# A change to a kernel

A Trainium2 kernel in Tile for eight cores. Each change is traced through the code before it is run; then its result is given, and at the end why.

## The inputs

From the reference program:

~~~python
D_MODEL = 1024
BATCH = 1
SEQ = 512
DEPTH = 1
HEAD_DIM = 64
SWA_HEADS = 8
SWA_KV_HEADS = 2
SWA_GROUP = SWA_HEADS // SWA_KV_HEADS
WINDOW = 128
DIFF_HEADS = 4
DIFF_VDIM = 2 * HEAD_DIM
BLOCK = 128
D_FF = 2816
CONV_WIDTH = 3
RMS_EPS = 1e-6
NEG_INF = -1e30
SWA_Q = SWA_HEADS * HEAD_DIM
SWA_KV = SWA_KV_HEADS * HEAD_DIM
DIFF_QK = DIFF_HEADS * 2 * HEAD_DIM
DIFF_V = DIFF_HEADS * DIFF_VDIM
IN_COLS = SWA_Q + 2 * SWA_KV + 2 * DIFF_QK + DIFF_V + 2 * D_MODEL
kernel_name = "hybrid_swa_sink_diffattn_alibi_convffn_adaln"
_drawn_inputs = setup_float32
def setup_float32(seed: int = 0) -> dict:
    key = jax.random.key(0)
    ks = jax.random.split(key, 20)
    nrm = lambda k, shape, s: jax.random.normal(k, shape, jnp.float32) * s
    D = D_MODEL
    return {
        "x": nrm(ks[0], (BATCH, SEQ, D), 1.0),
        "c": nrm(ks[1], (BATCH, D), 1.0),
        "w_ada": nrm(ks[2], (DEPTH, D, 6 * D), 0.5 * D ** -0.5),
        "b_ada": nrm(ks[3], (DEPTH, 6 * D), 0.02),
        "norm1_g": 1.0 + nrm(ks[4], (DEPTH, D), 0.02),
        "w_in": nrm(ks[5], (DEPTH, D, IN_COLS), D ** -0.5),
        "swa_sinks": nrm(ks[6], (DEPTH, SWA_HEADS), 1.0),
        "diff_lambda": nrm(ks[7], (DEPTH, 4, HEAD_DIM), 0.1),
        "diff_subln_g": 1.0 + nrm(ks[8], (DEPTH, DIFF_VDIM), 0.02),
        "w_branch_swa": nrm(ks[9], (DEPTH, SWA_Q, D), SWA_Q ** -0.5),
        "w_branch_diff": nrm(ks[10], (DEPTH, DIFF_V, D), DIFF_V ** -0.5),
        "w_out": nrm(ks[11], (DEPTH, D, D), D ** -0.5),
        "norm2_g": 1.0 + nrm(ks[12], (DEPTH, D), 0.02),
        "w_up": nrm(ks[13], (DEPTH, D, 2 * D_FF), D ** -0.5),
        "conv_w": nrm(ks[14], (DEPTH, CONV_WIDTH, D_FF), CONV_WIDTH ** -0.5),
        "conv_b": nrm(ks[15], (DEPTH, D_FF), 0.02),
        "w_down": nrm(ks[16], (DEPTH, D_FF, D), D_FF ** -0.5),
        "final_g": 1.0 + nrm(ks[17], (D,), 0.02),
    }
def setup_float32(seed=0):
    import zlib
    import numpy as np
    out = dict(_drawn_inputs(seed))
    spreads = {}
    factors = {'norm1_g': 8.0,
     'swa_sinks': 100.505,
     'diff_lambda': 3.973,
     'diff_subln_g': 27.309,
     'norm2_g': 8.0,
     'conv_b': 22.233,
     'final_g': 24.826}
    for name, (base, spread) in spreads.items():
        noise = np.random.default_rng([zlib.crc32(name.encode()), seed]).standard_normal(out[name].shape)
        drawn = base * np.exp(spread * noise) if base else spread * noise
        out[name] = __import__('jax').numpy.asarray(drawn.astype(out[name].dtype))
    for name, factor in factors.items():
        out[name] = (out[name] * factor).astype(out[name].dtype)
    return out
def setup_inputs():
    return {k: jnp.asarray(v).astype(jnp.bfloat16) for k, v in setup_float32(0).items()}
~~~

## The kernel

This version passes the check below.

~~~python
import ml_dtypes
import numpy as np
from concourse import mybir, bass
import concourse.tile as tile
BF = mybir.dt.bfloat16
F16 = mybir.dt.float16
F32 = mybir.dt.float32
ALU = mybir.AluOpType
ACTF = mybir.ActivationFunctionType
GROUPS = [list(range(8))]
EPS = 1e-6
ALL8 = ("core_a", "core_b", "hbm")
def input_shard_spec():
    return {
        "c": (None, ALL8),
        "w_ada": (None, ALL8, None),
        "norm2_g": (None, ALL8),
        "final_g": (ALL8,),
        "swa_sinks": (None, ("core_b", "hbm")),
        "w_branch_swa": (None, None, ALL8),
        "w_branch_diff": (None, None, ALL8),
        "w_out": (None, None, ALL8),
        "w_down": (None, None, ALL8),
    }
def _neg_bias_tables():
    q = np.arange(128)[:, None]
    swa = np.zeros((8, 128, 2, 384), np.float32)
    dif = np.zeros((8, 128, 512), np.float32)
    for core in range(8):
        p, j = core % 4, core // 4
        delta = 128 * (1 + j) + q - np.arange(384)[None, :]
        for e in range(2):
            slope = 2.0 ** -(2 * p + e + 1)
            swa[core, :, e, :] = np.where((delta >= 0) & (delta < 128), slope * delta, 1e30)
        delta = 128 * (2 + j) + q - np.arange(512)[None, :]
        dif[core] = np.where(delta >= 0, 2.0 ** (-2.0 * (p + 1)) * (delta - 256), 1e30)
    return swa.astype(ml_dtypes.bfloat16), dif.astype(ml_dtypes.bfloat16)
def kernel(tc, ins, outs):
    nc = tc.nc
    swa_np, dif_np = _neg_bias_tables()
    swa_tab = nc.inline_tensor(swa_np.reshape(8, 128, 768), name="swa_tab")
    dif_tab = nc.inline_tensor(dif_np, name="dif_tab")
    id_tab = nc.inline_tensor(np.eye(128, dtype=np.float32), name="id_tab")
    out = outs[0][0]
    pid = nc.sync.partition_id()
    pid_v = nc.vector.partition_id()
    qoff = [nc.vector.snap((pid_v & 4) * 32 + 256 * h) for h in range(2)]
    doff = nc.vector.snap(pid_v * 128)
    pr = pid & 3
    kvg = (pid >> 1) & 1
    w_in = ins["w_in"][0]
    w_ada = ins["w_ada"][0]
    w_up = ins["w_up"][0].rearrange("(k p) c -> p k c", p=128)
    w_in_v = w_in.rearrange("(k p) c -> p k c", p=128)
    x = ins["x"][0]
    with (
        tc.sbuf_pool(name="sb", bufs=1) as sb,
        tc.sbuf_pool(name="wk", bufs=2) as wk,
        tc.psum_pool(name="mm", bufs=3) as pmm,
        tc.psum_pool(name="sc", bufs=3) as psc,
        tc.psum_pool(name="tr", bufs=2) as ptr,
    ):
        T = lambda shape, dt, name: sb.tile(shape, dt, name=name)
        g_mod = T([128, 8, 16], F32, "g_mod")
        g_att = [T([128, 8, 256], F16, f"g_att{i}") for i in range(2)]
        g_mrg = [T([128, 8, 256], F16, f"g_mrg{i}") for i in range(2)]
        g_x1 = [T([128, 8, 256], BF, f"g_x1{i}") for i in range(2)]
        g_xs = [T([128, 8, 2], F32, f"g_xs{i}") for i in range(2)]
        g_act = [[T([128, 8, 256], BF, f"g_act{i}{t}") for t in range(3)] for i in range(2)]
        g_fin = [T([128, 8, 256], BF, f"g_fin{i}") for i in range(2)]
        g_fs = [T([128, 8, 2], F32, f"g_fs{i}") for i in range(2)]
        g_modb = T([128, 8, 24], F32, "g_modb")
        g_modc = T([128, 8, 8], F32, "g_modc")
        shared = [g_mod, g_modb, g_modc, *g_att, *g_mrg, *g_x1, *g_xs, *g_act[0], *g_act[1], *g_fin, *g_fs]
        crow = T([1, 128], BF, "crow")
        rows = T([64, 128], BF, "rows")
        rows2 = T([2, 128], BF, "rows2")
        rowsb = T([4, 384], BF, "rowsb")
        xs = [T([128, 1024], BF, f"x{b}") for b in range(4)]
        wada1 = T([128, 2048], BF, "wada1")
        wada2 = T([128, 4096], BF, "wada2")
        wqa = T([128, 8, 128], BF, "wqa")
        wqd = T([128, 8, 128], BF, "wqd")
        wkd = T([128, 8, 128], BF, "wkd")
        wka = T([128, 8, 2, 64], BF, "wka")
        wv = T([128, 8, 192], BF, "wv")
        wg = T([128, 8, 2, 128], BF, "wg")
        nbs = T([128, 2, 384], BF, "nbs")
        nbd = T([128, 512], BF, "nbd")
        wba = T([128, 4, 128], BF, "wba")
        wbd = T([128, 4, 128], BF, "wbd")
        wo = T([128, 8, 128], BF, "wo")
        wup = T([128, 8, 2, 384], BF, "wup")
        wdn = T([128, 8, 3, 128], BF, "wdn")
        xown = T([128, 4, 128], BF, "xown")
        snk = T([128, 2], BF, "snk")
        lamr = T([128, 4, 64], BF, "lamr")
        fgb = T([128, 128], BF, "fgb")
        idf = T([128, 128], F32, "idf")
        order, queued = [], []
        def after(inst, dep, cls):
            tc.add_manual_dep(
                inst.ins, dep.ins.name, mybir.DependencyInfo(cls, mybir.DependencyReason.DATA), reason="dma pacing")
        def D(o, i, small=False, depth=3):
            inst = nc.sync.dma_start(o, i)
            if order:
                after(inst, order[-1], mybir.DependencyClass.NoSync)
            order.append(inst)
            if not small:
                if len(queued) >= depth:
                    after(inst, queued[-depth], mybir.DependencyClass.Sync)
                queued.append(inst)
            return inst
        DA = nc.scalar.dma_start
        nc.vector.memset(rows[:], 0.0)
        nc.vector.memset(wdn[:, 7, :, :], 0.0)
        ncol = T([128, 4], F32, "ncol")
        nc.vector.memset(ncol[:], -0.5)
        tjunk = T([128, 1], F32, "tjunk")
        nc.scalar.activation(tjunk[:], ncol[:, 0:1], ACTF.Exp)
        D(crow[:], ins["c"][:, :], True)
        D(wada1[:], w_ada[:, 0:2048])
        for b in range(2):
            D(xs[b][:], x[128 * b:128 * b + 128, :])
        DA(idf[:], id_tab[:, :])
        nc.gpsimd.dma_start(rows[0:48, :], ins["b_ada"][0].rearrange("(a b) -> a b", a=48))
        nc.gpsimd.dma_start(rows[48:56, :], ins["norm1_g"][0].rearrange("(a b) -> a b", a=8))
        def load_rest():
            D(wkd[:], w_in_v[:, :, bass.ds(pr * 128 + 1280, 128)])
            for b in range(2, 4):
                D(xs[b][:], x[128 * b:128 * b + 128, :])
            D(rows2[0:1, :], ins["norm2_g"][:, :], True)
            D(rows2[1:2, :], ins["diff_subln_g"][:, :], True)
            D(snk[:], ins["swa_sinks"][:, :].partition_broadcast(128).rearrange("p o c -> p (o c)"), True)
            D(lamr[:], ins["diff_lambda"][0].partition_broadcast(128), True)
            D(wqd[:], w_in_v[:, :, bass.ds(pr * 128 + 768, 128)])
            D(nbd[:], dif_tab[bass.ds(pid, 1), :, :].rearrange("o p c -> (o p) c"))
            D(wv[:, :, 64:192], w_in_v[:, :, bass.ds(pr * 128 + 1792, 128)])
            D(wka[:, :, 0, :], w_in_v[:, :, bass.ds(kvg * 64 + 512, 64)])
            D(wv[:, :, 0:64], w_in_v[:, :, bass.ds(kvg * 64 + 640, 64)])
            D(wqa[:], w_in_v[:, :, bass.ds(pr * 128, 128)])
            D(nbs[:].rearrange("p e c -> p (e c)"), swa_tab[bass.ds(pid, 1), :, :].rearrange("o p c -> (o p) c"))
            for g in range(2):
                D(wg[:, :, g, :], w_in_v[:, :, bass.ds(pid * 128 + 2304 + 1024 * g, 128)])
            D(wada2[:, 0:3072], w_ada[:, 2048:5120])
            D(wba[:], ins["w_branch_swa"][0].rearrange("(k p) c -> p k c", p=128))
            D(wbd[:], ins["w_branch_diff"][0].rearrange("(k p) c -> p k c", p=128))
            D(wo[:], ins["w_out"][0].rearrange("(k p) c -> p k c", p=128))
            uoff = nc.s_assert_within(nc.sync.snap(pid * 384 - (pid >> 2) * ((pid >> 1) & 1) * (pid & 1) * 256), 0, 2432)
            D(rowsb[0:3, :], ins["conv_w"][0][:, bass.ds(uoff, 384)], True)
            D(rowsb[3:4, :], ins["conv_b"][:, bass.ds(uoff, 384)], True)
            wupv = w_up.rearrange("p k (g c) -> p k g c", g=2)
            for g in range(2):
                for k in (0, 4):
                    D(wup[:, k:k + 4, g, :], wupv[:, k:k + 4, g, bass.ds(uoff, 384)], depth=2)
            D(wada2[:, 3072:4096], w_ada[:, 5120:6144], depth=2)
            wd = ins["w_down"][0]
            wdv = wd[0:2688, :].rearrange("(r p t) c -> p r (t c)", r=7, t=3)
            for r, n in ((0, 4), (4, 3)):
                D(wdn[:, r:r + n, :, :].rearrange("p r t c -> p r (t c)"), wdv[:, r:r + n, :], depth=1)
            D(wdn[86:128, 7, :, :].rearrange("p t c -> p (t c)"), wd[2690:2816, :].rearrange("(p t) c -> p (t c)", t=3))
            D(wdn[85:86, 7, 1:3, :].rearrange("p t c -> p (t c)"), wd[2688:2690, :].rearrange("(p t) c -> p (t c)", t=2))
            D(fgb[:], ins["final_g"][:].partition_broadcast(128))
        load_rest()
        idh = T([128, 128], F16, "idh")
        idb = T([128, 128], BF, "idb")
        nc.vector.tensor_copy(idh[:], idf[:])
        nc.vector.tensor_copy(idb[:], idf[:])
        ones = T([128, 128], F16, "ones")
        nc.vector.memset(ones[:], 1.0)
        acth = T([128, 3, 514], F16, "acth")
        def rsqrt_into(dst, ssq, n, w):
            t = wk.tile([128, w], F32, name="rsq_t", bufs=4)
            nc.vector.tensor_scalar(t[:], ssq, 1.0 / n, EPS, op0=ALU.mult, op1=ALU.add)
            nc.gpsimd.tensor_tensor(dst, t[:], ncol[:, 0:w], op=ALU.pow)
        with tc.collective(replica_groups=GROUPS, shared_outs=[t[:] for t in shared], sems=len(shared)) as cc:
            sems = list(cc.sems)
            def send(dst, src):
                s = sems.pop(0)
                inc = cc.remote_dma_broadcast_einops(dst[:], src, remote_sem=s, repeat="R p f -> S p R f")
                cc.wait_inc(s, inc, acquire=[dst[:]])
            def send_sums(dst, ms):
                t = wk.tile([128, 2], F32, name="sums")
                nc.vector.tensor_scalar(t[:], ms, EPS / 8, None, op0=ALU.add)
                send(dst, t[:])
            def total(dst, g):
                nc.vector.tensor_reduce(dst[:], g[:].rearrange("p r b -> p b r"), axis=mybir.AxisListType.X, op=ALU.add)
            first = len(nc.cur_bb.bb.instructions)
            one1 = T([1, 1], BF, "one1")
            nc.vector.memset(one1[:], 1.0)
            ps_c0 = ptr.tile([128, 1], F32, name="tr")
            nc.tensor.matmul(ps_c0[:], crow[:], one1[:], start=True, stop=True)
            th = T([128, 1], F32, "th")
            nc.scalar.activation(th[:], ps_c0[:], ACTF.Tanh, scale=0.5)
            cs = T([128, 1], F32, "cs")
            nc.vector.scalar_tensor_tensor(cs[:], th[:], 1.0, ps_c0[:], op0=ALU.add, op1=ALU.mult)
            cs2 = T([128, 2], BF, "cs2")
            nc.vector.tensor_scalar(cs2[:, 0:1], cs[:], 0.5, None, op0=ALU.mult)
            nc.vector.scalar_tensor_tensor(cs2[:, 1:2], cs[:], 0.5, cs2[:, 0:1], op0=ALU.mult, op1=ALU.subtract)
            def part(w, c0, n, dst):
                ps = ptr.tile([128, n, 2], F32, name="tr")
                for c in range(n):
                    nc.tensor.matmul(ps[:, c, :], w[:, 128 * (c0 + c):128 * (c0 + c) + 128], cs2[:], start=True, stop=True)
                t = T([128, n], F32, f"part{n}")
                nc.vector.tensor_reduce(t[:], ps[:], axis=mybir.AxisListType.X, op=ALU.add)
                send(dst, t[:])
            def whole(dst, g, n, b0):
                t = T([128, n], F32, f"whole{n}")
                nc.vector.tensor_reduce(t[:], g[:].rearrange("p r c -> p c r"), axis=mybir.AxisListType.X, op=ALU.add)
                nc.vector.tensor_tensor(dst, t[:], col[:, b0:b0 + n], op=ALU.add)
            def warm(n, src, width=512):
                for _ in range(n):
                    ps = psc.tile([128, width], F32, name="sc")
                    nc.tensor.matmul(ps[:], src[:, 0:128], src[:, 0:width], start=True, stop=True)
            hT = T([128, 8, 512], F16, "hT")
            hq = T([128, 8, 256], F16, "hq")
            qd_sb = T([128, 256], F16, "qd")
            qa_sb = T([128, 256], F16, "qa")
            kd_sb = T([128, 512], F16, "kd")
            ka_sb = T([128, 512], F16, "ka")
            v_sb = T([128, 4, 192], F16, "v")
            gate = [[T([128, 256], F16, f"gate{i}{g}") for g in range(2)] for i in range(2)]
            sq_junk = T([128, 2, 512], BF, "sqj")
            mod1 = T([128, 16], F32, "mod1")
            G1 = T([128, 8], F32, "G1")
            r1 = T([128, 4], F32, "r1")
            ssq = T([128, 4, 2], F32, "ssq")
            tot = T([128, 4], F32, "tot")
            psts = {}
            def stats_s(b):
                xb = xs[b]
                nc.scalar.activation(sq_junk[:, 0, :], xb[:, 0:512], ACTF.Square, scale=1.0 / 32, accum_out=ssq[:, b, 0:1])
            def stats_v(b):
                xb = xs[b]
                nc.vector.tensor_tensor_reduce(
                    sq_junk[:, 1, :], xb[:, 512:1024], xb[:, 512:1024], 1.0 / 1024, EPS, ALU.mult, ALU.add, ssq[:, b, 1:2])
                nc.vector.tensor_tensor(tot[:, b:b + 1], ssq[:, b, 0:1], ssq[:, b, 1:2], op=ALU.add)
                nc.gpsimd.tensor_tensor(r1[:, b:b + 1], tot[:, b:b + 1], ncol[:, 0:1], op=ALU.pow)
            def turn(b):
                if b % 2 == 0:
                    psts[b // 2] = [ptr.tile([128, 4, 256], F16, name="tr") for _ in range(2)]
                pst = psts[b // 2]
                xr = wk.tile([128, 1024], F16, name="xr")
                nc.vector.tensor_scalar(xr[:], xs[b][:], r1[:, b:b + 1], None, op0=ALU.mult)
                o = 128 * (b % 2)
                for c in range(8):
                    nc.tensor.transpose(pst[c // 4][:, c % 4, o:o + 128], xr[:, 128 * c:128 * c + 128], idh[:])
            def hidden(h, cs):
                for c in cs:
                    o = hT[:, c, 256 * h:256 * h + 256]
                    i = psts[h][c // 4][:, c % 4, :]
                    if c >= 4:
                        nc.scalar.activation(o, i, ACTF.Identity, scale=G1[:, c:c + 1], bias=mod1[:, c:c + 1])
                    else:
                        nc.vector.tensor_scalar(o, i, G1[:, c:c + 1], mod1[:, c:c + 1], op0=ALU.mult, op1=ALU.add)
            def own_cols(h, ks=(0, 4)):
                for k in ks:
                    nc.vector.tensor_copy(hq[:, k:k + 4, 128 * h:128 * h + 128], hT[:, k:k + 4, bass.ds(qoff[h], 128)])
            def proj_kd(h):
                s = slice(256 * h, 256 * h + 256)
                ps = pmm.tile([128, 256], F32, name="mm")
                for k in (0, 4, 1, 5, 2, 6, 3, 7):
                    nc.tensor.matmul(ps[:], wkd[:, k, :], hT[:, k, s], start=(k == 0), stop=(k == 7))
                nc.scalar.copy(kd_sb[:, s], ps[:])
            kas = {}
            def ka_mm(h):
                ps = kas[h] = pmm.tile([128, 256], F32, name="mm")
                for k in range(8):
                    nc.tensor.matmul(ps[:], wka[:, k, :, :], hT[:, k, 256 * h:256 * h + 256], start=(k == 0), stop=(k == 7))
            def ka_copy(h):
                nc.vector.tensor_copy(ka_sb[:, 256 * h:256 * h + 256], kas[h][:])
            def proj_q(dst, w, s):
                ps = pmm.tile([128, s.stop - s.start], F32, name="mm")
                for k in range(8):
                    nc.tensor.matmul(ps[:], w[:, k, :], hq[:, k, s], start=(k == 0), stop=(k == 7))
                nc.scalar.mul(dst[:, s], ps[:], -0.125)
            def proj_v(h, copy, bs=(0, 1)):
                for b in bs:
                    ps = pmm.tile([128, 192], F32, name="mm")
                    for k in range(8):
                        nc.tensor.matmul(
                            ps[:], hT[:, k, 256 * h + 128 * b:256 * h + 128 * b + 128], wv[:, k, :], start=(k == 0), stop=(k == 7))
                    copy(v_sb[:, 2 * h + b, :], ps[:])
            def gates(h, g):
                ps = pmm.tile([128, 256], F32, name="mm")
                for k in range(8):
                    nc.tensor.matmul(ps[:], wg[:, k, g, :], hT[:, k, 256 * h:256 * h + 256], start=(k == 0), stop=(k == 7))
                return lambda: nc.scalar.activation(gate[h][g][:], ps[:], ACTF.Tanh, scale=0.5)
            nsnk = T([128, 2], F32, "nsnk")
            nlam = T([128, 1], F32, "nlam")
            slg = T([128, 1], F32, "slg")
            col2 = T([128, 2], F32, "col2")
            def attention_constants():
                nc.vector.tensor_scalar(nsnk[:], snk[:], -1.0, None, op0=ALU.mult)
                lprod = T([128, 2, 64], F32, "lprod")
                lsum = T([128, 2], F32, "lsum")
                for i in range(2):
                    nc.vector.tensor_tensor_reduce(
                        lprod[:, i, :], lamr[:, 2 * i, :], lamr[:, 2 * i + 1, :], 1.0, 0.0, ALU.mult, ALU.add, lsum[:, i:i + 1])
                lexp = T([128, 2], F32, "lexp")
                nc.scalar.activation(lexp[:], lsum[:], ACTF.Exp)
                nc.vector.scalar_tensor_tensor(nlam[:], lexp[:, 1:2], -0.2, lexp[:, 0:1], op0=ALU.add, op1=ALU.subtract)
            def norm_columns():
                ps_r2 = ptr.tile([128, 2], BF, name="tr")
                nc.tensor.transpose(ps_r2[:], rows2[:], idb[0:2, 0:2])
                nc.vector.tensor_copy(col2[:], ps_r2[:])
                nc.vector.tensor_scalar(slg[:], col2[:, 1:2], 0.8, None, op0=ALU.mult)
            class Attention:
                def __init__(self, h):
                    self.h = h
                    self.ka0, na = (0, 256) if h == 0 else (128, 384)
                    nd = 256 if h == 0 else 512
                    self.nd, self.na = nd, na
                    self.units = [
                        (qd_sb[64 * m:64 * m + 64, 128 * h:128 * h + 128], kd_sb[64 * m:64 * m + 64, 0:nd], nbd[:, 512 - nd:512], 3.0e38, nd)
                        for m in range(2)
                    ] + [
                        (qa_sb[64 * e:64 * e + 64, 128 * h:128 * h + 128], ka_sb[64 * e:64 * e + 64, self.ka0:self.ka0 + na],
                         nbs[:, e, 384 - na:384], nsnk[:, e:e + 1], na)
                        for e in range(2)
                    ]
                    self.pay = T([128, 256], F16, f"attn{h}")
                    self.negm, self.l, self.z, self.es = (
                        wk.tile([128, n], F32, name=i) for i, n in (("negm", 4), ("l", 4), ("z", 4), ("es", 2)))
                    self.P, self.dg, self.ps, self.pt, self.s = {}, {}, {}, {}, {}
                def scores(self, u):
                    q, k, nb, init, n = self.units[u]
                    self.ps[u] = psc.tile([128, n], F32, name="sc")
                    nc.tensor.matmul(self.ps[u][:], q, k, start=True, stop=True)
                def soft_v(self, u):
                    q, k, nb, init, n = self.units[u]
                    s = self.s[u] = wk.tile([128, 512], F32, name="s", bufs=3)
                    negm = self.negm[:, u:u + 1]
                    nc.vector.tensor_tensor_reduce(s[:, 0:n], self.ps[u][:], nb, 1.0, init, ALU.add, ALU.min, negm)
                def soft_s(self, u):
                    n, s, negm = self.units[u][4], self.s[u], self.negm[:, u:u + 1]
                    p = self.P[u] = wk.tile([128, 512], F16, name=f"p{u}")
                    nc.scalar.activation(p[:, 0:n], s[:, 0:n], ACTF.Exp, scale=-1.0, bias=negm, accum_out=self.l[:, u:u + 1])
                    if u >= 2:
                        nc.scalar.activation(self.es[:, u - 2:u - 1], nsnk[:, u - 2:u - 1], ACTF.Exp, scale=-1.0, bias=negm)
                def diag(self, us):
                    z = self.z[:, us[0]:us[-1] + 1]
                    if us[0] == 0:
                        nc.vector.reciprocal(z, self.l[:, 0:2])
                    else:
                        nc.vector.tensor_tensor(z, self.l[:, 2:4], self.es[:], op=ALU.add)
                        nc.vector.reciprocal(z, z)
                    for u in us:
                        d = self.dg[u] = wk.tile([128, 128], F16, name="dg", bufs=6)
                        if u == 1:
                            nc.vector.tensor_scalar(d[:], idh[:], self.z[:, u:u + 1], nlam[:], op0=ALU.mult, op1=ALU.mult)
                        else:
                            nc.vector.tensor_scalar(d[:], idh[:], self.z[:, u:u + 1], None, op0=ALU.mult)
                def turned(self, us, scalar):
                    n = self.nd if us[0] == 0 else self.na
                    ps = psc.tile([128, n // 128, 128], F32, name="sc")
                    for kb in range(n // 128):
                        for i, u in enumerate(us):
                            nc.tensor.matmul(
                                ps[:, kb, :], self.P[u][:, 128 * kb:128 * kb + 128], self.dg[u][:],
                                start=(i == 0), stop=(i == len(us) - 1))
                    pt = self.pt[us[0]] = wk.tile([128, 4, 128], F16, name="pt", bufs=3)
                    (nc.scalar.copy if scalar else nc.vector.tensor_copy)(pt[:, 0:n // 128, :], ps[:])
                def value_d(self):
                    ps, n = ptr.tile([128, 128], F32, name="tr"), self.nd // 128
                    for kb in range(n):
                        nc.tensor.matmul(ps[:], self.pt[0][:, kb, :], v_sb[:, kb, 64:192], start=(kb == 0), stop=(kb == n - 1))
                    osq = wk.tile([128, 128], F32, name="osq")
                    oss = wk.tile([128, 1], F32, name="oss")
                    nc.scalar.activation(osq[:], ps[:], ACTF.Square, accum_out=oss[:])
                    self.od = wk.tile([128, 128], F16, name="od")
                    nc.vector.tensor_copy(self.od[:], ps[:])
                    rr = self.rr = wk.tile([128, 1], F32, name="rr")
                    rsqrt_into(rr[:], oss[:], 128, 1)
                def value_a(self):
                    ps, n = ptr.tile([128, 128], F32, name="tr"), self.na // 128
                    for kb in range(n):
                        for e in range(2):
                            nc.tensor.matmul(
                                ps[64 * e:64 * e + 64, :], v_sb[:, self.ka0 // 128 + kb, 0:64], self.pt[2 + e][:, kb, :],
                                start=(kb == 0), stop=(kb == n - 1))
                    nc.scalar.copy(self.pay[:, 0:128], ps[:])
                def finish_d(self):
                    dr = wk.tile([128, 128], F16, name="dg", bufs=6)
                    nc.vector.tensor_scalar(dr[:], idh[:], self.rr[:], None, op0=ALU.mult)
                    ps = ptr.tile([128, 128], F32, name="tr")
                    nc.tensor.matmul(ps[:], self.od[:], dr[:], start=True, stop=True)
                    nc.vector.tensor_scalar(self.pay[:, 128:256], ps[:], slg[:], None, op0=ALU.mult)
            bps = {}
            def branch_mm(h, g):
                ps = bps[h, g] = pmm.tile([128, 2, 128], F32, name="mm")
                for k in range(4):
                    rhs = g_att[h][:, :, 128 * g:128 * g + 128].rearrange("p (j r) c -> p r j c", j=2)[:, k]
                    nc.tensor.matmul(ps[:], (wba, wbd)[g][:, k, :], rhs, start=(k == 0), stop=(k == 3))
            def branch(h):
                t = []
                for g in range(2):
                    tt = wk.tile([128, 256], F16, name=f"br{g}")
                    nc.vector.scalar_tensor_tensor(
                        tt[:], gate[h][g][:], 1.0, bps[h, g][:].rearrange("p j c -> p (j c)"), op0=ALU.add, op1=ALU.mult)
                    t.append(tt)
                mg = T([128, 256], F16, f"mg{h}")
                nc.vector.tensor_tensor(mg[:], t[0][:], t[1][:], op=ALU.add)
                send(g_mrg[h], mg[:])
            over = T([128, 1], F16, "over")
            nc.vector.memset(over[:], 1.0 / 1024)
            g1h = T([128, 1], F32, "g1h")
            G2 = T([128, 1], F32, "G2")
            cw = T([128, 3, 4], F32, "cw")
            sh2h = T([128, 8], F16, "sh2h")
            upb = T([128, 6], F32, "upb")
            cbp = T([128, 3], F32, "cbp")
            g2b = T([128, 128], F16, "g2b")
            x1T = T([128, 512], BF, "x1T")
            xT = T([128, 512], BF, "xT")
            ops = {}
            def out_mm(h):
                ps = pmm.tile([128, 256], F32, name="mm")
                for k in range(8):
                    nc.tensor.matmul(ps[:], wo[:, k, :], g_mrg[h][:, k, :], start=(k == 0), stop=(k == 7))
                ops[h] = ps
            def out_proj(h):
                s = slice(256 * h, 256 * h + 256)
                ps = ops[h]
                nc.vector.scalar_tensor_tensor(x1T[:, s], ps[:], g1h[:], xT[:, s], op0=ALU.mult, op1=ALU.add)
                pay = T([128, 256], BF, f"x1p{h}")
                nc.scalar.activation(pay[:], x1T[:, s], ACTF.Identity, scale=G2[:])
                send(g_x1[h], pay[:])
                sqs = wk.tile([128, 256], BF, name="x1sqb")
                nc.vector.tensor_tensor(sqs[:], x1T[:, s], x1T[:, s], op=ALU.mult)
                ps_s = ptr.tile([128, 2], F32, name="tr")
                for b in range(2):
                    nc.tensor.matmul(ps_s[:, b:b + 1], sqs[:, 128 * b:128 * b + 128], over[:], start=True, stop=True)
                send_sums(g_xs[h], ps_s[:])
            r2b = [T([128, 256], F16, f"r2b{h}") for h in range(2)]
            h2 = hT[:, :, 0:256].bitcast(BF)
            r2s = {}
            def norm2(h):
                tot = wk.tile([128, 2], F32, name="n2t")
                total(tot, g_xs[h])
                r2s[h] = T([128, 2], F32, f"n2r{h}")
                nc.gpsimd.tensor_tensor(r2s[h][:], tot[:], ncol[:, 0:2], op=ALU.pow)
            def spread(h):
                ps = ptr.tile([128, 256], F32, name="tr")
                for b in range(2):
                    d = wk.tile([128, 128], F16, name="dgf")
                    nc.vector.tensor_scalar(d[:], idh[:], r2s[h][:, b:b + 1], None, op0=ALU.mult)
                    nc.tensor.matmul(ps[:, 128 * b:128 * b + 128], ones[:], d[:], start=True, stop=True)
                nc.scalar.copy(r2b[h][:], ps[:])
            actT = [[T([128, 256], BF, f"act{i}{t}") for t in range(3)] for i in range(2)]
            ups = {}
            def up_mm(h, t, between=None):
                pss = ups[h, t] = []
                for pool, name in ((pmm, "mm"), (psc, "sc")):
                    g = len(pss)
                    if g and between:
                        between()
                    ps = pool.tile([128, 256], F32, name=name)
                    for k in range(8):
                        x = g_x1[0][:, k, :] if h == 0 else h2[:, k, :]
                        nc.tensor.matmul(ps[:], wup[:, k, g, t:384:3], x, start=(k == 0), stop=(k == 7))
                    pss.append(ps)
            c0s, ges, ggs = {}, {}, {}
            def up_a(h, t):
                a = acth[:, t, 256 * h + 2:256 * h + 258]
                if h == 0:
                    nc.vector.tensor_tensor(a, ups[h, t][0][:], r2b[0][:], op=ALU.mult)
                else:
                    nc.scalar.copy(a, ups[h, t][0][:])
            def up_taps(h, t):
                o = 256 * h
                c0s[h, t] = [wk.tile([128, 256], F16, name=n) for n in ("c0", "m0")]
                for i, k in ((0, 2), (1, 0)):
                    nc.scalar.mul(c0s[h, t][i][:], acth[:, t, o + k:o + k + 256], cw[:, t, k:k + 1])
            def up_conv(h, t):
                o = 256 * h
                c1 = wk.tile([128, 256], F16, name="c1")
                nc.vector.scalar_tensor_tensor(
                    c1[:], acth[:, t, o + 1:o + 257], cw[:, t, 1:2], c0s[h, t][0][:], op0=ALU.mult, op1=ALU.add)
                c2 = wk.tile([128, 256], F16, name="c2")
                nc.vector.tensor_tensor(c2[:], c1[:], c0s[h, t][1][:], op=ALU.add)
                ges[h, t] = wk.tile([128, 256], F16, name="ge")
                nc.scalar.activation(ges[h, t][:], c2[:], ACTF.Gelu, bias=cbp[:, t:t + 1])
                ggs[h, t] = ups[h, t][1]
            def up_g(t):
                ggs[0, t] = wk.tile([128, 256], F32, name="gg")
                nc.vector.tensor_tensor(ggs[0, t][:], ups[0, t][1][:], r2b[0][:], op=ALU.mult)
            def up_c(h, t):
                nc.vector.scalar_tensor_tensor(
                    actT[h][t][:], ggs[h, t][:], upb[:, 3 + t:4 + t], ges[h, t][:], op0=ALU.add, op1=ALU.mult)
                send(g_act[h][t], actT[h][t][:])
            def scale_h2(c):
                (nc.vector if c < 6 else nc.gpsimd).tensor_tensor(
                    h2[:, c:c + 2, :], g_x1[1][:, c:c + 2, :],
                    r2b[1][:].unsqueeze(1).broadcast_to([128, 2, 256]), op=ALU.mult)
            dps = {}
            def down_mm(h, t):
                if t == 0:
                    dps[h] = [(pmm, psc)[h].tile([128, 128], F32, name=("mm", "sc")[h]) for _ in range(2)]
                    for b in range(2):
                        o = 256 * h + 128 * b
                        nc.tensor.matmul(dps[h][b][:], x1T[:, o:o + 128], idb[:], start=True, stop=False)
                for b in range(2):
                    for r in range(8):
                        nc.tensor.matmul(
                            dps[h][b][:], g_act[h][t][:, r, 128 * b:128 * b + 128], wdn[:, r, t, :],
                            start=False, stop=(t == 2 and r == 7))
            def down(h):
                pss = dps[h]
                pay = T([128, 256], BF, f"fin{h}")
                junk = wk.tile([128, 128], F32, name="fjunk")
                fss = wk.tile([128, 2], F32, name="fss")
                for b in range(2):
                    nc.scalar.activation(junk[:], pss[b][:], ACTF.Square, scale=1.0 / 32, accum_out=fss[:, b:b + 1])
                    if b == 0:
                        nc.vector.tensor_tensor(pay[:, 0:128], pss[0][:], fgb[:], op=ALU.mult)
                send_sums(g_fs[h], fss[:])
                nc.vector.tensor_tensor(pay[:, 128:256], pss[1][:], fgb[:], op=ALU.mult)
                send(g_fin[h], pay[:])
            def final(h):
                tot = wk.tile([128, 2], F32, name="fnt")
                total(tot, g_fs[h])
                rf = wk.tile([128, 2], F32, name="fnr")
                nc.gpsimd.tensor_tensor(rf[:], tot[:], ncol[:, 0:2], op=ALU.pow)
                for b in range(2):
                    o = wk.tile([128, 8, 128], BF, name="fo", bufs=4)
                    src = g_fin[h][:, :, 128 * b:128 * b + 128]
                    row = 256 * h + 128 * b
                    nc.vector.tensor_scalar(o[:], src, rf[:, b:b + 1], None, op0=ALU.mult)
                    (nc.sync, nc.scalar)[b].dma_start(out[row:row + 128, :], o[:].rearrange("p r c -> p (r c)"))
            def own_x():
                ps = ptr.tile([128, 512], BF, name="tr")
                for b in range(4):
                    nc.vector.tensor_copy(xown[:, b, :], xs[b][:, bass.ds(doff, 128)])
                    nc.tensor.transpose(ps[:, 128 * b:128 * b + 128], xown[:, b, :], idb[:])
                nc.vector.tensor_copy(xT[:], ps[:])
            def second_mod():
                modb = T([128, 3, 8], F32, "modb")
                whole(modb[:].rearrange("p s c -> p (s c)"), g_modb, 24, 16)
                own = T([128, 3], F32, "own")
                nc.vector.tensor_copy(own[:], modb[:, :, bass.ds(pid_v, 1)].rearrange("p s o -> p (s o)"))
                nc.vector.tensor_scalar(g1h[:], own[:, 0:1], 0.5, None, op0=ALU.mult)
                nc.vector.scalar_tensor_tensor(G2[:], own[:, 2:3], 1.0, col2[:, 0:1], op0=ALU.add, op1=ALU.mult)
                nc.vector.tensor_copy(sh2h[:], modb[:, 1, :])
            def third_mod():
                modc = T([128, 8], F32, "modc")
                whole(modc[:], g_modc, 8, 40)
                own2 = T([128, 1], F32, "own2")
                nc.vector.tensor_copy(own2[:], modc[:, bass.ds(pid_v, 1)])
                dgg = T([128, 128], F16, "dgg")
                nc.vector.tensor_scalar(dgg[:], idh[:], own2[:], None, op0=ALU.mult)
                ops["dgg"] = dgg
            def third_mod_spread():
                dgg = ops["dgg"]
                ps = ptr.tile([128, 128], F32, name="tr")
                nc.tensor.matmul(ps[:], ones[:], dgg[:], start=True, stop=True)
                nc.scalar.copy(g2b[:], ps[:])
            def conv_columns():
                ps = ptr.tile([128, 3, 4], BF, name="tr")
                for t in range(3):
                    nc.tensor.transpose(ps[:, t, :], rowsb[:, t:384:3], idb[0:4, 0:4])
                nc.vector.tensor_copy(cw[:], ps[:])
            def up_bias():
                ps = ptr.tile([128, 6], F32, name="tr")
                for g in range(2):
                    for t in range(3):
                        for k in range(8):
                            nc.tensor.matmul(
                                ps[:, 3 * g + t:3 * g + t + 1], wup[:, k, g, t:384:3], sh2h[:, k:k + 1],
                                start=(k == 0), stop=(k == 7))
                ops["upb"] = ps
            def up_bias_done():
                nc.vector.tensor_copy(upb[:], ops["upb"][:])
                nc.vector.tensor_reduce(cbp[:], cw[:, :, 0:3], axis=mybir.AxisListType.X, op=ALU.add)
                nc.vector.tensor_tensor(cbp[:], cbp[:], upb[:, 0:3], op=ALU.mult)
                nc.vector.tensor_tensor(cbp[:], cbp[:], cw[:, :, 3], op=ALU.add)
                nc.vector.tensor_scalar(acth[:, :, 0:2], upb[:, 0:3].unsqueeze(2).broadcast_to([128, 3, 2]), -1.0, None, op0=ALU.mult)
            def gate_down(engine, r, n):
                w = wdn[:, r:r + n, :, :].rearrange("p r t c -> p (r t) c")
                engine.tensor_tensor(w, w, g2b[:].unsqueeze(1).broadcast_to([128, 3 * n, 128]), op=ALU.mult)
            part(wada1, 0, 16, g_mod)
            warm(3, xs[0])
            stats_s(0)
            stats_v(0)
            stats_s(1)
            stats_v(1)
            col = T([128, 64], F32, "col")
            ps_rows = ptr.tile([128, 64], BF, name="tr")
            nc.tensor.transpose(ps_rows[:], rows[:], idb[0:64, 0:64])
            warm(1, xs[0])
            nc.scalar.copy(col[:], ps_rows[:])
            turn(0)
            turn(1)
            stats_s(2)
            whole(mod1[:], g_mod, 16, 0)
            nc.vector.scalar_tensor_tensor(G1[:], mod1[:, 8:16], 1.0, col[:, 48:56], op0=ALU.add, op1=ALU.mult)
            warm(2, xs[0])
            hidden(0, (0, 4, 1, 5))
            stats_v(2)
            stats_s(3)
            hidden(0, (2, 6, 3, 7))
            proj_kd(0)
            stats_v(3)
            own_cols(0)
            warm(1, xs[0])
            proj_q(qd_sb, wqd, slice(0, 128))
            turn(2)
            a0, a1 = Attention(0), Attention(1)
            a0.scores(0)
            a0.scores(1)
            turn(3)
            a0.soft_v(0)
            a0.soft_v(1)
            hidden(1, range(8))
            warm(1, xs[0])
            attention_constants()
            norm_columns()
            nc.vector.tensor_copy(wka[:, :, 1, :], wka[:, :, 0, :])
            own_cols(1)
            a0.soft_s(0)
            a0.soft_s(1)
            proj_kd(1)
            a0.diag((0, 1))
            proj_q(qd_sb, wqd, slice(128, 256))
            a0.turned((0, 1), False)
            a1.scores(0)
            a1.scores(1)
            a1.soft_v(0)
            a1.soft_s(0)
            proj_q(qa_sb, wqa, slice(0, 256))
            a1.soft_v(1)
            a1.soft_s(1)
            ka_mm(0)
            ka_copy(0)
            a0.scores(2)
            a0.scores(3)
            a0.soft_v(2)
            a0.soft_v(3)
            a0.soft_s(2)
            a0.soft_s(3)
            a1.diag((0, 1))
            proj_v(0, nc.vector.tensor_copy)
            a1.turned((0, 1), True)
            a0.value_d()
            ka_mm(1)
            a0.diag((2, 3))
            a0.turned((2,), False)
            a0.turned((3,), True)
            ka_copy(1)
            proj_v(1, nc.scalar.copy, (0,))
            a0.value_a()
            a0.finish_d()
            send(g_att[0], a0.pay[:])
            a1.scores(2)
            a1.scores(3)
            a1.soft_v(2)
            a1.soft_v(3)
            proj_v(1, nc.scalar.copy, (1,))
            a1.soft_s(2)
            a1.soft_s(3)
            part(wada2, 0, 24, g_modb)
            a1.value_d()
            gate00 = gates(0, 0)
            gate01 = gates(0, 1)
            a1.diag((2, 3))
            a1.turned((2,), False)
            a1.turned((3,), True)
            gate00()
            gate10 = gates(1, 0)
            a1.value_a()
            a1.finish_d()
            send(g_att[1], a1.pay[:])
            gate01()
            gate10()
            own_x()
            conv_columns()
            second_mod()
            branch_mm(0, 0)
            branch_mm(0, 1)
            branch(0)
            gates(1, 1)()
            gjunk = T([128, 1], F32, "gjunk")
            nc.scalar.activation(gjunk[:], gate[1][1][:, 0:1], ACTF.Gelu)
            part(wada2, 24, 8, g_modc)
            branch_mm(1, 0)
            branch_mm(1, 1)
            branch(1)
            up_bias()
            out_mm(0)
            third_mod()
            third_mod_spread()
            warm(2, xs[0])
            out_proj(0)
            gate_down(nc.vector, 4, 2)
            gate_down(nc.vector, 6, 2)
            out_mm(1)
            for r in range(4):
                gate_down(nc.gpsimd, r, 1)
            warm(2, xs[0])
            out_proj(1)
            warm(2, xs[0])
            norm2(0)
            up_bias_done()
            up_mm(0, 0)
            spread(0)
            up_mm(0, 1)
            norm2(1)
            up_a(0, 0)
            up_taps(0, 0)
            spread(1)
            up_mm(0, 2)
            up_a(0, 1)
            up_conv(0, 0)
            up_g(0)
            up_taps(0, 1)
            scale_h2(0)
            scale_h2(6)
            up_c(0, 0)
            scale_h2(2)
            scale_h2(4)
            up_mm(1, 0)
            up_conv(0, 1)
            up_g(1)
            up_a(0, 2)
            up_taps(0, 2)
            up_c(0, 1)
            up_mm(1, 1)
            up_a(1, 0)
            up_taps(1, 0)
            up_conv(0, 2)
            up_g(2)
            up_mm(1, 2)
            up_a(1, 1)
            up_conv(1, 0)
            up_c(0, 2)
            up_taps(1, 1)
            up_conv(1, 1)
            up_c(1, 0)
            for t in range(3):
                down_mm(0, t)
            up_a(1, 2)
            up_taps(1, 2)
            up_c(1, 1)
            up_conv(1, 2)
            up_c(1, 2)
            down(0)
            for t in range(3):
                down_mm(1, t)
            down(1)
            final(0)
            final(1)
        last = {}
        for inst in nc.cur_bb.bb.instructions[first:]:
            e = inst.engine
            if e not in (mybir.EngineType.PE, mybir.EngineType.DVE, mybir.EngineType.Activation):
                continue
            if e in last:
                tc.add_manual_dep(
                    inst, last[e].name,
                    mybir.DependencyInfo(mybir.DependencyClass.NoSync, mybir.DependencyReason.DATA), reason="program order")
            last[e] = inst
~~~

## The check

Each version is built for the chip and then run in the instruction-level simulator with its race detector on. The run must end, and the outputs must be finite and agree with the reference within bounds. A version can fail by a data race, a semaphore race, a deadlock, NaN or inf, wrong values, a read of memory that it has not written, or a refusal by the build. The simulator fills memory that was never written with NaN and refuses most reads of bytes that still belong to an earlier tile. Tile gives a tile its slot at its first write; tiles of one tag take their slots in the order in which the code first writes them, while other ready work may be reordered; a deadlock over slots is found when the kernel is built.

## Change 1, to the kernel above

~~~diff
--- before.py
+++ after.py
@@ -116,19 +116,20 @@
         nc.vector.memset(wdn[:, 7, :, :], 0.0)
         ncol = T([128, 4], F32, "ncol")
         nc.vector.memset(ncol[:], -0.5)
+        epsc = T([128, 1], F32, "epsc")
+        nc.vector.memset(epsc[:], EPS)
         tjunk = T([128, 1], F32, "tjunk")
         nc.scalar.activation(tjunk[:], ncol[:, 0:1], ACTF.Exp)
-        D(crow[:], ins["c"][:, :], True)
+        DA(crow[:], ins["c"][:, :])
+        D(xs[0][:], x[0:128, :])
         D(wada1[:], w_ada[:, 0:2048])
-        for b in range(2):
+        for b in range(1, 4):
             D(xs[b][:], x[128 * b:128 * b + 128, :])
         DA(idf[:], id_tab[:, :])
         nc.gpsimd.dma_start(rows[0:48, :], ins["b_ada"][0].rearrange("(a b) -> a b", a=48))
         nc.gpsimd.dma_start(rows[48:56, :], ins["norm1_g"][0].rearrange("(a b) -> a b", a=8))
         def load_rest():
             D(wkd[:], w_in_v[:, :, bass.ds(pr * 128 + 1280, 128)])
-            for b in range(2, 4):
-                D(xs[b][:], x[128 * b:128 * b + 128, :])
             D(rows2[0:1, :], ins["norm2_g"][:, :], True)
             D(rows2[1:2, :], ins["diff_subln_g"][:, :], True)
             D(snk[:], ins["swa_sinks"][:, :].partition_broadcast(128).rearrange("p o c -> p (o c)"), True)
@@ -186,6 +187,7 @@
             def total(dst, g):
                 nc.vector.tensor_reduce(dst[:], g[:].rearrange("p r b -> p b r"), axis=mybir.AxisListType.X, op=ALU.add)
             first = len(nc.cur_bb.bb.instructions)
+            ids = [i for i in nc.cur_bb.bb.instructions if i.engine == mybir.EngineType.DVE and "TensorLoad" in type(i).__name__]
             one1 = T([1, 1], BF, "one1")
             nc.vector.memset(one1[:], 1.0)
             ps_c0 = ptr.tile([128, 1], F32, name="tr")
@@ -227,6 +229,12 @@
             ssq = T([128, 4, 2], F32, "ssq")
             tot = T([128, 4], F32, "tot")
             psts = {}
+            def stats_all(b):
+                tot_b = tot[:, b:b + 1]
+                nc.scalar.activation(
+                    sq_junk[:].rearrange("p a c -> p (a c)"), xs[b][:], ACTF.Square, scale=1.0 / 32, accum_out=ssq[:, b, 0:1])
+                nc.gpsimd.tensor_tensor(tot_b, ssq[:, b, 0:1], epsc[:], op=ALU.add)
+                nc.gpsimd.tensor_tensor(r1[:, b:b + 1], tot_b, ncol[:, 0:1], op=ALU.pow)
             def stats_s(b):
                 xb = xs[b]
                 nc.scalar.activation(sq_junk[:, 0, :], xb[:, 0:512], ACTF.Square, scale=1.0 / 32, accum_out=ssq[:, b, 0:1])
@@ -517,17 +525,17 @@
                 send_sums(g_fs[h], fss[:])
                 nc.vector.tensor_tensor(pay[:, 128:256], pss[1][:], fgb[:], op=ALU.mult)
                 send(g_fin[h], pay[:])
-            def final(h):
+            rfs = {}
+            def final_r(h):
                 tot = wk.tile([128, 2], F32, name="fnt")
                 total(tot, g_fs[h])
-                rf = wk.tile([128, 2], F32, name="fnr")
-                nc.gpsimd.tensor_tensor(rf[:], tot[:], ncol[:, 0:2], op=ALU.pow)
-                for b in range(2):
-                    o = wk.tile([128, 8, 128], BF, name="fo", bufs=4)
-                    src = g_fin[h][:, :, 128 * b:128 * b + 128]
-                    row = 256 * h + 128 * b
-                    nc.vector.tensor_scalar(o[:], src, rf[:, b:b + 1], None, op0=ALU.mult)
-                    (nc.sync, nc.scalar)[b].dma_start(out[row:row + 128, :], o[:].rearrange("p r c -> p (r c)"))
+                rfs[h] = wk.tile([128, 2], F32, name="fnr")
+                nc.gpsimd.tensor_tensor(rfs[h][:], tot[:], ncol[:, 0:2], op=ALU.pow)
+            def final(h, b):
+                o = wk.tile([128, 8, 128], BF, name="fo", bufs=4)
+                row = 256 * h + 128 * b
+                nc.vector.tensor_scalar(o[:], g_fin[h][:, :, 128 * b:128 * b + 128], rfs[h][:, b:b + 1], None, op0=ALU.mult)
+                (nc.sync, nc.scalar)[b].dma_start(out[row:row + 128, :], o[:].rearrange("p r c -> p (r c)"))
             def own_x():
                 ps = ptr.tile([128, 512], BF, name="tr")
                 for b in range(4):
@@ -578,31 +586,28 @@
             def gate_down(engine, r, n):
                 w = wdn[:, r:r + n, :, :].rearrange("p r t c -> p (r t) c")
                 engine.tensor_tensor(w, w, g2b[:].unsqueeze(1).broadcast_to([128, 3 * n, 128]), op=ALU.mult)
-            part(wada1, 0, 16, g_mod)
-            warm(3, xs[0])
             stats_s(0)
             stats_v(0)
+            part(wada1, 0, 16, g_mod)
+            warm(2, xs[0])
             stats_s(1)
             stats_v(1)
+            turn(0)
             col = T([128, 64], F32, "col")
             ps_rows = ptr.tile([128, 64], BF, name="tr")
             nc.tensor.transpose(ps_rows[:], rows[:], idb[0:64, 0:64])
             warm(1, xs[0])
             nc.scalar.copy(col[:], ps_rows[:])
-            turn(0)
             turn(1)
-            stats_s(2)
+            stats_all(2)
+            stats_s(3)
             whole(mod1[:], g_mod, 16, 0)
             nc.vector.scalar_tensor_tensor(G1[:], mod1[:, 8:16], 1.0, col[:, 48:56], op0=ALU.add, op1=ALU.mult)
-            warm(2, xs[0])
-            hidden(0, (0, 4, 1, 5))
-            stats_v(2)
-            stats_s(3)
-            hidden(0, (2, 6, 3, 7))
+            warm(1, xs[0])
+            hidden(0, (0, 4, 1, 5, 2, 6, 3, 7))
             proj_kd(0)
+            own_cols(0)
             stats_v(3)
-            own_cols(0)
-            warm(1, xs[0])
             proj_q(qd_sb, wqd, slice(0, 128))
             turn(2)
             a0, a1 = Attention(0), Attention(1)
@@ -747,9 +752,13 @@
             for t in range(3):
                 down_mm(1, t)
             down(1)
-            final(0)
-            final(1)
-        last = {}
+            final_r(0)
+            final(0, 0)
+            final_r(1)
+            final(0, 1)
+            final(1, 0)
+            final(1, 1)
+        last = {mybir.EngineType.DVE: ids[-1]}
         for inst in nc.cur_bb.bb.instructions[first:]:
             e = inst.engine
             if e not in (mybir.EngineType.PE, mybir.EngineType.DVE, mybir.EngineType.Activation):
~~~

### Trace

1. The diff, hunk by hunk.
 - A new `epsc` [128,1] F32 in `sb`, set by a VectorE memset. `crow` moves from `D` to `DA` (ScalarE queue). `xs[0]` loads before `wada1`, and `xs[1..3]` load after it.
 - `load_rest` loses its loads of `xs[2]` and `xs[3]`.
 - `ids` collects the DVE instructions whose class name contains "TensorLoad".
 - A new `stats_all(b)` works on `sq_junk`, `ssq[:, b, 0:1]`, `tot` and `r1`.
 - `final` is split into `final_r(h)` and `final(h, b)`, with `rfs[h]` on tag `fnr`.
 - The opening sequence is reordered. `stats_s(0)` and `stats_v(0)` come before `part`, and the warm counts shrink. `turn(0)` moves above the `ps_rows` transpose. `stats_all(2)` replaces the pair for block 2, and `hidden(0, ...)` becomes one call. PSUM tag `tr` is touched.
 - The tail calls are reordered, and `last` is seeded with `ids[-1]` for DVE.

2. Loads. Does every `xs[b]` still have a writer before its first read? `D(xs[0][:], x[0:128, :])` and the loop `range(1, 4)` write blocks 0, 1, 2 and 3, all traced before the collective block. `crow` is written by `DA` before `nc.tensor.matmul(ps_c0[:], crow[:], one1[:], ...)`. Tile tracks both read-after-write pairs. Pacing in `D` starts with `xs[0]`, since `order` is empty at that point. The non-small list begins xs0, wada1, xs1, xs2; the fourth waits for `queued[-3]`, which is xs0. The chain only points backwards, so it has no cycle.

3. `epsc` and `stats_all`. Operands: `nc.gpsimd.tensor_tensor(tot_b, ssq[:, b, 0:1], epsc[:], op=ALU.add)` has three SBUF operands of shape [128,1], all F32. GpSimd has no PSUM access by the Trainium skill's PSUM page, and none is asked of it here. `epsc` is filled by the memset. The ScalarE accumulate covers all 1024 columns with scale 1/32, so the sum is mean(x²); EPS is added once, then the power -0.5 is taken. For the old pair, half the columns came from ScalarE and half from `tensor_tensor_reduce` with factor 1/1024 and initial EPS. The values are the same. `sq_junk[:]` is [128,2,512], which the rearrange turns into [128,1024], matching `xs[b][:]`. `ssq[:, 2, 1:2]` is no longer written, and the printed `stats_all(2)` never reads it.

4. Blocks 0, 1 and 3: `stats_s` and `stats_v` are both still called for each. `stats_v(3)` comes after `own_cols(0)` and before `turn(3)`, so `r1[:, 3:4]` exists before the scaling reads it. `r1[:, 2:3]` is produced before `turn(2)`.

5. Tag `tr` in the opening. How many slots are there? `ptr` is `tc.psum_pool(name="tr", bufs=2)`, and every tile from it is named `"tr"`. With `mm` 3, `sc` 3 and `tr` 2 the pools fill 8 banks, which is all of PSUM, so `tr` has exactly two slots of 2 KiB.

6. Walking the first writes on `tr` in the new code order:
 - `ps_c0`: slot 0. Its last reader is the `scalar_tensor_tensor` that writes `cs`, so it frees.
 - `ps` of `part(wada1, 0, 16, g_mod)`: slot 1. It is read by the `tensor_reduce` into `t`, so it frees.
 - `turn(0)`: b % 2 == 0, so `psts[0] = [ptr.tile([128, 4, 256], F16, name="tr") for _ in range(2)]`. Each tile is 4·256·2 = 2048 bytes, one bank. The c = 0 transpose first writes tile 0 and the c = 4 transpose first writes tile 1. Both slots are now held by `psts[0]`.
 - `ps_rows = ptr.tile([128, 64], BF, name="tr")`: first written by `nc.tensor.transpose(ps_rows[:], rows[:], idb[0:64, 0:64])`. It is the third live tile on a tag of two slots.

7. Can a `psts[0]` slot free before `ps_rows` is written? The readers of `psts[0]` are in `hidden(0, ...)`: `i = psts[h][c // 4][:, c % 4, :]`. Tile 0 is last read at c = 3 and tile 1 at c = 7. Both also take more writes from `turn(1)`, which uses `psts[b // 2]` with b = 1, columns 128:256. So neither frees until `turn(1)` and all four chunks of that tile in `hidden(0)` have run.

8. What does `hidden(0)` need? For c < 4 it reads `G1[:, c:c + 1], mod1[:, c:c + 1]` in the VectorE `tensor_scalar`; for c >= 4 it reads the same two as ScalarE scale and bias. `mod1` comes from `whole(mod1[:], g_mod, 16, 0)`, whose last line is `nc.vector.tensor_tensor(dst, t[:], col[:, b0:b0 + n], op=ALU.add)`, a read of `col[:, 0:16]`. `G1` also reads `col[:, 48:56]`. `col` has one writer, `nc.scalar.copy(col[:], ps_rows[:])`, and that needs the `ps_rows` transpose.

9. The loop then closes: the `ps_rows` transpose needs a `tr` slot; a slot frees only after `hidden(0)`; `hidden(0)` needs `mod1`; `mod1` needs `col`; `col` needs `ps_rows`. Could the scheduler take the `ps_rows` transpose ahead of `turn(0)`? Tiles of one tag are first written in code order, and the closing loop adds a NoSync edge between consecutive PE instructions, so the transposes of `turn(0)` stand before it. Reordering gives no way out.

10. Is this a property of the old order too? Formerly `ps_rows` was written right after `part`'s tile and copied to `col` before `turn(0)` took the two slots. Slots then went `ps_c0`, `part`, `ps_rows`, then the `psts[0]` pair, and `ps_rows` was released by the `col` copy, which depends on nothing in `psts[0]`. The move of one line creates the cycle.

11. The tail. `fnr` and `fnt` have two buffers in `wk` and two tiles each, so `rfs[0]` and `rfs[1]` are live together within capacity. `fo` has four buffers for four tiles. `final(0, 1)` after `final_r(1)` only interleaves reads, and `rfs[0]` is written before both of its readers.

12. `ids[-1]` assumes that a DVE instruction with "TensorLoad" in its class name precedes the block. `nc.vector.partition_id()` is the likely source, but the class names are not printed, so nothing is concluded from that line. If it is found, the added edge points backwards, to an instruction traced before `first`.

13. Weighing. Loads, statistics and tail close on printed lines. The `tr` cycle is certain on every schedule, since it rests on two slots, a first-write order and data dependences alone. The forecast is that the slot allocation stalls at `ps_rows` and the build reports a deadlock, before any value is computed.

Verdict before the run: it deadlocks (chance of passing: 3 in 100).

### Result

The version deadlocked.

~~~text
concourse.bass_interp.DeadlockException: Deadlock detected!
Tile tr_359 (needed by I-360, InstMatmult from kernel.py::598) is waiting for a slot of tag 'tr' (without tag= or offset=, a tile's tag is its name) of pool 'tr' (bufs=2); all of that tag's slots are held by tr_346, tr_347.
If the tiles on a line above must be live at the same time, raise bufs= for their tag or give some of them another tag.
Core 0, ins I-362, InstMatmult from kernel.py::216 deadlocked waiting for instruction I-360, InstMatmult from kernel.py::598 to start in instruction I-362
Core 0, ins I-363, InstTensorCopy from kernel.py::600 deadlocked waiting for instruction I-360, InstMatmult from kernel.py::598 to complete in instruction I-363
Core 0, ins I-366, InstMatmult from kernel.py::255 deadlocked waiting for instruction I-362, InstMatmult from kernel.py::216 to start in instruction I-366
Core 0, ins I-367, InstMatmult from kernel.py::255 deadlocked waiting for instruction I-366, InstMatmult from kernel.py::255 to start in instruction I-367
Core 0, ins I-368, InstMatmult from kernel.py::255 deadlocked waiting for instruction I-366, InstMatmult from kernel.py::255 to start in instruction I-368
Core 0, ins I-370, InstMatmult from kernel.py::255 deadlocked waiting for instruction I-369, InstMatmult from kernels/tile
~~~

## Trying a fix

Steps 6 to 9 found this: `tr_359` is `ps_rows`, I-360 its transpose, I-363 the copy into `col`; `tr_346` and `tr_347` are the `psts[0]` pair. Giving `ps_rows` a slot of `pmm` supplies the missing bank and keeps the early `turn(0)`.

~~~diff
--- before.py
+++ after.py
@@ -595,5 +595,5 @@
             turn(0)
             col = T([128, 64], F32, "col")
-            ps_rows = ptr.tile([128, 64], BF, name="tr")
+            ps_rows = pmm.tile([128, 64], BF, name="mm")
             nc.tensor.transpose(ps_rows[:], rows[:], idb[0:64, 0:64])
             warm(1, xs[0])
~~~

`ps_rows` becomes the first tile written on tag `mm`, which has three slots and no user before `proj_kd(0)`; the copy into `col` releases it without needing `psts[0]`. The tile takes 128 bytes of a bank, so PSUM stays at eight banks. `turn(2)` asks for the `tr` pair only after `hidden(0)`. The remaining risk is a fault in the moved loads, `stats_all` or the tail that the deadlock hid; none shows in the code, so a pass is likely. Chance of passing: 91 in 100.

The patched version passed the check.

The pass confirms that the cycle over `tr` is gone and that no second failure stood behind it in the simulator; the patched version was not run on a chip. The patch cures the fault for the check and adds no order. It gives up one of three `mm` slots, briefly and before `proj_kd(0)`, and no part of the change. Moving `turn(0)` below the copy into `col` would also break the cycle, but undo that move.

## Why change 1 failed

The deciding rule is that a tag with two slots cannot take a third first write until a holder is released, and first writes keep code order. It comes from `bufs=2`, the stated check and the message. In the passing kernel `ps_rows` was written before `turn(0)`, and the copy into `col` released its slot with no need of `psts[0]`.

On a chip. The build stops while the instructions are being ordered, so no program exists and nothing reaches a chip.

The trace in hindsight. Steps 6, 8 and 9 decided it and hold: two slots held and a third tile asked for, `hidden(0)` traced back to `col`, and the loop closed. The bank count 3 + 3 + 2 = 8, the 2,048-byte tiles and the `queued[-3]` pacing recount.

Step 12 left an unprinted class name open. The patched version passed with that line untouched, so `ids` was not empty. Its pass also covers the moved loads, `stats_all` and the split `final` together, as far as the simulator checks them; no run tested one of them alone, and on a chip they are not run.

To carry over. When a call that first-writes tiles of a tag is moved earlier, count the tag's live slots at the next first write, and check whether the accesses that must finish to free them depend on the very tile that is waiting, or on an instruction ordered behind its first write.
